# A change to a kernel

A Trainium2 kernel in raw Bass. Each change is traced through the code before it is run; then its result is given, and at the end why.

## The inputs

From the reference program:

~~~python
D_MODEL = 1024
BATCH = 1
SEQ = 512
DEPTH = 1
CHUNK = 64
EPS = 1e-6
FOX_HEADS = 8
FOX_DH = 64
Q_BLOCK = 128
GDN_HEADS = 4
GDN_DK = 128
GDN_DV = 128
CONV_W = 4
PEER_HEADS = 8
N_KEYS = 128
N_EXPERTS = N_KEYS * N_KEYS
PEER_DQ = 256
PEER_TOPK = 16
PEER_BLOCK = 128
FOX_W = FOX_HEADS * FOX_DH
GDN_KW = GDN_HEADS * GDN_DK
GDN_VW = GDN_HEADS * GDN_DV
SPLITS = (FOX_W, FOX_W, FOX_W, FOX_HEADS, GDN_KW, GDN_KW, GDN_VW, GDN_VW, GDN_HEADS, GDN_HEADS, D_MODEL, D_MODEL)
IN_W = sum(SPLITS)
kernel_name = "hybrid_fox_gdn_peer_block"
_drawn_inputs = setup_inputs
def setup_inputs(seed: int = 0) -> dict:
    key = jax.random.key(seed)
    ks = jax.random.split(key, 24)
    f32 = jnp.float32
    D = D_MODEL
    def nrm(k, shape, scale):
        return jax.random.normal(k, shape, f32) * scale
    def gain(k, shape):
        return 1.0 + 0.01 * jax.random.normal(k, shape, f32)
    dt = jnp.exp(jax.random.uniform(ks[9], (DEPTH, GDN_HEADS), f32, math.log(1e-3), math.log(0.1)))
    return {
        "x": nrm(ks[0], (BATCH, SEQ, D), 1.0),
        "c": nrm(ks[1], (BATCH, D), 1.0),
        "w_ada": nrm(ks[2], (DEPTH, D, 6 * D), 0.5 * D ** -0.5),
        "b_ada": nrm(ks[3], (DEPTH, 6 * D), 0.02),
        "g_pre_mix": gain(ks[4], (DEPTH, D)),
        "g_post_mix": gain(ks[5], (DEPTH, D)),
        "w_in": nrm(ks[6], (DEPTH, D, IN_W), D ** -0.5),
        "b_fgate": 3.0 + 0.1 * jax.random.normal(ks[7], (DEPTH, FOX_HEADS), f32),
        "fox_w_o": nrm(ks[8], (DEPTH, FOX_W, D), FOX_W ** -0.5),
        "conv_w": nrm(ks[10], (DEPTH, CONV_W, 2 * GDN_KW + GDN_VW), CONV_W ** -0.5),
        "a_log": jnp.log(jax.random.uniform(ks[11], (DEPTH, GDN_HEADS), f32, 1.0, 16.0)),
        "dt_bias": dt + jnp.log(-jnp.expm1(-dt)),
        "gdn_norm_w": gain(ks[12], (DEPTH, GDN_DV)),
        "gdn_w_o": nrm(ks[13], (DEPTH, GDN_VW, D), GDN_VW ** -0.5),
        "b_branch_gate": nrm(ks[14], (DEPTH, 2, D), 0.02),
        "w_out": nrm(ks[15], (DEPTH, D, D), D ** -0.5),
        "g_pre_ffn": gain(ks[16], (DEPTH, D)),
        "g_post_ffn": gain(ks[17], (DEPTH, D)),
        "peer_w_query": nrm(ks[18], (DEPTH, D, PEER_HEADS * PEER_DQ), D ** -0.5),
        "peer_keys1": nrm(ks[19], (DEPTH, N_KEYS, PEER_DQ // 2), (PEER_DQ // 2) ** -0.5),
        "peer_keys2": nrm(ks[20], (DEPTH, N_KEYS, PEER_DQ // 2), (PEER_DQ // 2) ** -0.5),
        "peer_u": nrm(ks[21], (DEPTH, N_EXPERTS, D), D ** -0.5),
        "peer_v": nrm(ks[22], (DEPTH, N_EXPERTS, D), D ** -0.5),
    }
def setup_inputs(seed=0):
    import zlib
    import numpy as np
    out = dict(_drawn_inputs(seed))
    spreads = {}
    factors = {'g_pre_mix': 2.699,
     'g_post_mix': 3.088,
     'gdn_norm_w': 3.849,
     'b_branch_gate': 3.715,
     'g_post_ffn': 8.0}
    for name, (base, spread) in spreads.items():
        noise = np.random.default_rng([zlib.crc32(name.encode()), seed]).standard_normal(out[name].shape)
        drawn = base * np.exp(spread * noise) if base else spread * noise
        out[name] = __import__('jax').numpy.asarray(drawn.astype(out[name].dtype))
    for name, factor in factors.items():
        out[name] = (out[name] * factor).astype(out[name].dtype)
    return out
~~~

## The kernel

This version passes the check below. Parts that the changes do not touch are left out, as marked.

~~~python
from contextlib import ExitStack
import numpy as np
import concourse.bass as bass
from concourse import mybir
P = 128
D = 1024
KD = D // P
S = 512
NT = S // P
HS = S // 2
HT = NT // 2
FH, FDH = 8, 64
GH = 4
CH = 64
CONV = 4
PH = 8
NK = 128
TOPK = 16
EPS = 1e-6
# ... lines 20 to 25 left out
NDG = 4
LAG = (2, 2)
# ... lines 28 to 34 stand in the diff
N_F = 12
N_MIX = 3 * KD
N_ROW = 4 * KD
N_OUT = KD
N_Q = 16
W_COL = 0
W_CONV = W_COL + N_COL
W_GZ = W_CONV + N_CONV
W_F = W_GZ + N_GZ
W_ROW = W_F + N_F
# ... lines 45 to 58 left out
def deltanet_stages(u):
# ... lines 60 to 64 left out
        for n in (2 * g, 2 * g + 1):
            out += [(("ws", n), 0.9), (("os", n), 1.8)]
# ... lines 67 to 73 stand in the diff
def last_stages(u):
    out = [(("onorm", u), 1.8)]
# ... lines 76 to 88 stand in the diff
    return sum(added_by_pe(m) for m in range(n))
PE_FIRST = count_pe(NEXP)
# ... lines 91 to 97 left out
def build_order():
    order = []
# ... lines 100 to 106 stand in the diff
    cut = [stage for stage, _ in last].index(("sc", 0, 0)) + 1
    now(last[:cut])
# ... lines 109 to 142 left out
}
def jobs_of(stage):
# ... lines 145 to 150 stand in the diff
        out += [("PT", u, n - 2)] if 2 <= n < FH * HT + 2 else []
        return out + ([("O", u, (n - 3) // HT)] if n >= 3 and (n - 3) % HT == 0 else [])
# ... lines 153 to 156 left out
    if name == "out":
        u, half, c = a
# ... lines 159 to 165 left out
def psum_jobs(order):
    table, used, turn = {}, [0] * 8, 0
    for item in order:
        if item[0] != "pe":
            continue
        for job in jobs_of(item[1:]):
# ... lines 172 to 176 left out
            used[bank] += 1
# ... lines 178 to 185 stand in the diff
    with ctx:
        def sb(name, shape, dt=F32):
            return ctx.enter_context(nc.sbuf_tensor(name, shape, dt))
        def sem(name):
            return ctx.enter_context(nc.semaphore(name))
        ident = sb("ident", [P, P])
        ones = sb("ones", [P, P])
# ... lines 193 to 197 left out
        eps = sb("eps", [P, 1])
# ... lines 199 to 206 stand in the diff
        scale1 = sb("scale1", [P, KD])
        shift1 = sb("shift1", [P, KD])
        stat = sb("stat", [P, 56])
# ... lines 210 to 212 left out
        X = sb("X", [P, NT, D])
        mods = sb("mods", [P, 4, D])
        H2 = sb("H2", [P, NT, D])
# ... lines 216 to 218 left out
        kaug = sb("kaug", [P, FH, S])
        qaug = sb("qaug", [P, FH, HS])
        Vr = sb("Vr", [P, NT, S])
        gT = sb("gT", [P, N_CONV, HS])
        gzT = sb("gzT", [P, GH, HS])
        OT = sb("OT", [P, NT, HS])
        OBT = sb("OBT", [P, GH, HS])
        scores0 = sb("scores0", [P, HEADS, 2 * NK])
        FT = sb("FT", [P, 4, S])
        St = sb("St", [P, S])
        diag = sb("diag", [P, NDG, P])
        work = sb("work", [P, 2, 2 * NK])
# ... lines 231 to 238 left out
        dots = [sb(f"dots{p}", [P, TOPK]) for p in range(2)]
        acts = [sb(f"acts{p}", [P, TOPK]) for p in range(2)]
# ... lines 241 to 249 left out
        high = X[:, HT:NT, :].rearrange("p a (b t) -> p (a b) t", t=HS)
        Z, T1, T2, T3, T4 = (high[:, n, :] for n in range(5))
        CF = T3
        wsm = X[:, HT:NT, :].rearrange("p a d -> p (a d)")[:, 5 * HS:5 * HS + KD * 68].rearrange(
            "p (k m) -> p k m", k=KD)
        wsm_in = FT[:, 3, 0:KD * 16]
        sq = FT[:, :, :].rearrange("p a (b t) -> p (a b) t", b=2)
# ... lines 257 to 264 stand in the diff
            [kaug[:, t, :] for t in range(FH)] + [Vr[:, t, :] for t in range(NT)]
            + [qaug[:, 2 * t:2 * t + 2, :].rearrange("p a b -> p (a b)") for t in range(4)]
# ... lines 267 to 276 left out
        def bank(job):
            return PS[:, jobs[job][0], :]
# ... lines 279 to 284 left out
        x_landed = sem("x_landed")
        x2_landed = sem("x2_landed")
# ... lines 287 to 289 left out
        small_landed = sem("small_landed")
        aug_landed = sem("aug_landed")
        out_landed = sem("out_landed")
        pool_chain = sem("pool_chain")
        consts_ready = sem("consts_ready")
# ... lines 295 to 305 stand in the diff
        rows_ready = sem("rows_ready")
        cum_ready = sem("cum_ready")
# ... lines 308 to 322 left out
        ob_ready = sem("ob_ready")
# ... lines 324 to 329 stand in the diff
        top_ready = sem("top_ready")
        gate_ready = sem("gate_ready")
        dot_ready = sem("dot_ready")
        gelu_ready = sem("gelu_ready")
# ... lines 334 to 346 left out
        def wait_full(eng, job):
            eng.wait_ge(full[jobs[job][0]], jobs[job][1])
        def wait_free(eng, job):
            eng.wait_ge(free[jobs[job][0]], jobs[job][1])
        def frees(ins, job):
            ins.then_inc(free[jobs[job][0]], 1)
        def bcast(ap, n):
            return ap.unsqueeze(2).to_broadcast([ap.shape[0], ap.shape[1], n])
        def heads(ap):
            return ap.rearrange("p (h m) -> p h m", h=GH)
        def mid(ap, n):
            return ap.unsqueeze(1).to_broadcast([ap.shape[0], n, ap.shape[1]])
# ... lines 359 to 375 left out
        def _(sp):
# ... lines 377 to 390 left out
            sp.dma_start(hT[:, :, :], x_cols[1]).then_inc(xc_landed, 16)
# ... lines 392 to 398 left out
            for i in range(NT):
                sp.wait_ge(fin_ready, i + 1)
                sp.dma_start(out[i], X[:, i, :]).then_inc(out_landed, 16)
            sp.wait_ge(out_landed, 16 * NT)
        @block.gpsimd
        def _(pool):
            n_chain = [0]
            def link(ins):
# ... lines 407 to 412 stand in the diff
            pool.dma_start(convw[:, :, :], conv_cols).then_inc(small_landed, 16)
            link(pool.memset(small_b[:, :], 0.0))
# ... lines 415 to 426 stand in the diff
            link(pool.affine_select(out=blk, in_=blk, compare_op=ALU.is_ge, fill=0.0,
                                    base=0, pattern=[[-CH, P // CH], [0, CH]], channel_multiplier=1))
            link(pool.affine_select(out=near[:, :], in_=ones[:, :], compare_op=ALU.is_gt, fill=0.0,
                                    base=0, pattern=[[1, P]], channel_multiplier=-1))
            blk = near[:, :].rearrange("p (b i) -> p b i", i=16)
            link(pool.affine_select(out=blk, in_=blk, compare_op=ALU.is_ge, fill=0.0,
                                    base=0, pattern=[[-16, P // 16], [0, 16]], channel_multiplier=1))
# ... lines 434 to 445 left out
            pool.wait_ge(small_landed, 7 * 16)
            win = wsm_in.rearrange("p (k m) -> p k m", k=KD)
            link(pool.tensor_copy(wsm[:, :, 0:8], win[:, :, 0:8]))
# ... lines 449 to 454 stand in the diff
                    in_offset=bass.IndirectOffsetOnAxis(ap=idx_sb[p][:, k:k + 1], axis=0),
# ... lines 456 to 462 left out
            for n in range(NEXP + V_BEHIND):
                if n < NEXP:
# ... lines 465 to 467 left out
                    if n >= U_SLOTS[0]:
                        pool.wait_ge(dot_ready, n + 1 - U_SLOTS[0])
# ... lines 470 to 488 left out
            with pool.Fori(1, HEADS // 2) as b:
                for p in range(2):
                    head = b * 2 + (HEADS + p)
                    pool.wait_ge(idx_ready, head + 1)
                    pool.sem_inc(seen_pool, 1)
                    for k in range(0, TOPK, 2):
                        pool.wait_ge(dot_ready, head * TOPK + (k + 2 - U_SLOTS[1]))
                        pool.sem_inc(seen_pool, 1)
# ... lines 497 to 499 left out
                        pool.sem_inc(seen_pool, 1)
# ... lines 501 to 503 left out
        def _(act):
            n_chain = [0]
            def link(ins):
                n_chain[0] += 1
                ins.then_inc(act_chain, 1)
# ... lines 509 to 518 stand in the diff
                    act.activation(sq[:, k, :], hT[:, k, :], ACT.Square).then_inc(sq_ready, 1)
            def norm(u):
# ... lines 521 to 523 left out
                act.wait_ge(mod_cols, 2)
                for k in range(KD):
                    act.wait_ge(root_ready, KD * u + k + 1)
                    act.activation(hT[:, k, :], hT[:, k, :], ACT.Identity, bias=shift1[:, k:k + 1],
                                   scale=scale1[:, k:k + 1]).then_inc(h_ready, 1)
            def conv_silu_of(u, c):
                act.wait_ge(conv_ready, N_CONV * u + c + 1)
# ... lines 531 to 566 left out
                def stage(u, c):
                    wait_full(act, (which, u, c))
                    ps = bank((which, u, c))
                    span = cols(u)
                    act.mul(dst[0:FDH, 2 * c, span], ps[0:FDH, 0:HS], scale)
                    frees(act.mul(dst[0:FDH, 2 * c + 1, span], ps[FDH:P, 0:HS], scale), (which, u, c))
                return stage
            def fv(u, c):
                wait_full(act, ("fv", u, c))
# ... lines 576 to 597 stand in the diff
                      ("cols", u))
# ... lines 599 to 602 left out
            def att(u, n):
                if n < FH * HT:
                    act.wait_ge(smax_ready, FH * HT * u + n + 1)
# ... lines 606 to 627 left out
                def stage(g):
                    for job, name in pairs:
                        wait_full(act, (job, g))
                        frees(act.copy(dn[g // HT][name], bank((job, g))), (job, g))
# ... lines 632 to 644 left out
            def onorm(u):
                for j in range(2):
                    wait_full(act, ("oss", u, j))
                    frees(act.activation(dn[u][("u", "w")[j]], bank(("oss", u, j)), ACT.Sqrt, bias=eps[:, 0:1],
                                         scale=1.0 / P), ("oss", u, j))
            def gated(which, n):
# ... lines 651 to 665 stand in the diff
                                        accum_out=stat[:, 8 + 2 * t + half:9 + 2 * t + half]))
                link(act.activation(stat[:, 16 + t:17 + t], stat[:, 8 + 2 * t:9 + 2 * t], ACT.Identity,
# ... lines 668 to 677 stand in the diff
                    wait_full(act, ("h2T", t, half))
                    frees(act.copy(hT[:, 4 * half:4 * half + 4, i * P:(i + 1) * P],
# ... lines 680 to 687 left out
            def gate_exp(n, p):
                act.wait_ge(top_ready, n + 1)
                act.activation(gate[p][:, 0:TOPK], tops[p][:, :], ACT.Exp, bias=gate[p][:, TOPK:TOPK + 1],
                               accum_out=gate[p][:, TOPK + 1:TOPK + 2]).then_inc(gate_ready, 1)
# ... lines 692 to 697 stand in the diff
                act.mul(PS[:, BANK_Y + 1, :], nothing, 0.0).then_inc(y_zero, 1)
            def keep(t, static):
                if static:
                    act.wait_ge(y_whole, t + 1)
                    row = H2[:, t, :]
                else:
                    act.wait_ge(e_free, (t + 1) * (PH * TOPK) + LATER)
                    act.sem_inc(seen_act, 1)
                    row = H2[:, bass.ds(t, 1), :].rearrange("p a b -> p (a b)")
                act.copy(row[:, 0:S], PS[:, BANK_Y, :])
                act.copy(row[:, S:D], PS[:, BANK_Y + 1, :]).then_inc(y_out, 1)
                act.wait_ge(y_out, t + 1)
                if not static:
                    act.sem_inc(seen_act, 1)
            def root(t, static):
                if t if static else True:
                    act.wait_ge(fss_ready, t)
                if not static:
                    act.sem_inc(seen_act, 1)
                row = H2[:, t, :] if static else H2[:, bass.ds(t, 1), :].rearrange("p a b -> p (a b)")
                act.activation(flat[:, 0:D], row, ACT.Square, accum_out=stat[:, 32:33]).then_inc(fsq_ready, 1)
                act.wait_ge(fsq_ready, t + 1)
                if not static:
                    act.sem_inc(seen_act, 1)
                elif t:
                    act.wait_ge(fin_ready, t)
                act.activation(stat[:, 36:37], stat[:, 32:33], ACT.Sqrt, bias=eps[:, 0:1],
                               scale=1.0 / D).then_inc(fss_ready, 1)
            def sums(t):
                if t:
                    keep(t - 1, True)
# ... lines 729 to 748 stand in the diff
            for t in range(HT):
# ... lines 750 to 762 left out
        def _(dve):
            n_chain = [0]
            def link(ins):
# ... lines 766 to 807 stand in the diff
                dve.tensor_tensor_scan(CF[0:FH, :], scan_a[0:FH, :], T2[0:FH, :], carry[:, 0:1] if u else 0.0,
                                       ALU.mult, ALU.add).then_inc(cum_ready, 1)
                dve.wait_ge(cum_ready, 3 * u + 1)
# ... lines 811 to 818 stand in the diff
                link(dve.scalar_tensor_tensor(out=T2[a0:a1, :], in0=Z[a0:a1, :], scalar=0.0, in1=T1[a0:a1, :],
                                              op0=ALU.max, op1=ALU.add))
                link(dve.tensor_scalar(T2[a0:a1, :], T2[a0:a1, :], small_b[a0:a1, 2:3], -1.0, ALU.mult, ALU.mult))
                dve.tensor_tensor_scan(T3[a0:a1, :], scan_a[a0:a1, :], T2[a0:a1, :], 0.0, ALU.mult,
                                       ALU.add).then_inc(g_ready, 1)
                dve.wait_ge(g_ready, 2 * u + 1)
                g3 = T3[a0:a1, :].rearrange("p (n i) -> p n i", i=CH)
# ... lines 826 to 831 stand in the diff
            def conv(u, c):
                wait_free(dve, ("conv", u, c))
# ... lines 834 to 853 left out
                    dve.tensor_reduce(stat[:, n % 2:n % 2 + 1], bank(("S", u, n))[:, 0:w], AX.X, ALU.max,
                                      negate=True).then_inc(smax_ready, 1)
# ... lines 856 to 913 left out
                def stage(g):
                    t = dn[g // HT][name]
                    wait_full(dve, (job, g))
                    frees(dve.tensor_tensor(out=t, in0=bank((job, g)), in1=t, op=ALU.add), (job, g))
                    wait_free(dve, (job, g))
# ... lines 919 to 944 left out
            def onorm(u):
                for j in range(2):
# ... lines 947 to 952 left out
                    dve.tensor_tensor(out=o, in0=o, in1=gzT[:, 2 * j:2 * j + 2, :].rearrange("p a t -> p (a t)"),
                                      op=ALU.mult).then_inc(ob_ready, 2)
            def yab(u, c):
                wait_full(dve, ("yab", u, c))
                wait_free(dve, ("ga", u, c))
                wait_free(dve, ("gb", u, c))
                if c or u:
                    dve.wait_ge(mix_ready, KD * u + c)
                frees(dve.tensor_tensor(out=FT[:, 1, :], in0=bank(("yab", u, c)), in1=FT[:, 0, :], op=ALU.mult),
                      ("yab", u, c))
                wait_free(dve, ("yab", u, c))
# ... lines 964 to 987 stand in the diff
                dve.wait_ge(h2_ready, t + 1)
# ... lines 989 to 1077 left out
            def finish(t, at_t):
                dve.wait_ge(fss_ready, t + 1)
                chain(dve.reciprocal(stat[:, 44:45], stat[:, 36:37]))
                chain(dve.scalar_tensor_tensor(out=at_t(H2), in0=at_t(H2), scalar=stat[:, 44:45],
                                               in1=mods[:, 3, :], op0=ALU.mult, op1=ALU.mult))
# ... lines 1083 to 1094 stand in the diff
            for j in range(N_Q // 2):
# ... lines 1096 to 1119 left out
        def _(pe):
            n_w = [0]
            def weights(n, u=0):
                use = n_w[0]
                assert USES[use] == n and (use >= N_W) == (u == 1)
                n_w[0] += 1
                pe.wait_ge(w_landed[use % RING], 16 * (use // RING + 1))
                return ring[:, use % RING, :, :]
            def past(ins, first):
                if first and n_w[0] > 1:
                    ins.then_inc(w_used, 1)
            def begin(job):
                b, n = jobs[job]
                if n > 1:
                    pe.wait_ge(free[b], n - 1)
# ... lines 1135 to 1164 stand in the diff
                    ins = pe.matmul(ps[0:68, 0:HS], wsm[:, k, :], hT[:, k, :], start=(k == 0), stop=(k == KD - 1))
                done(ins, ("small", u))
# ... lines 1167 to 1172 left out
                def stage(u, c):
                    w = weights(base(c), u)
                    ps = begin((name, u, c))
                    done(project(w, ps[:, 0:HS], hT), (name, u, c))
# ... lines 1177 to 1190 left out
            def cols(u):
                pe.wait_ge(rows_ready, 3 * (u + 1))
                ps = begin(("cols", u))
                for i in range(HT):
                    ins = pe.transpose(ps[:, i * P:(i + 1) * P], R[:, i * P:(i + 1) * P], ident[:, :])
# ... lines 1196 to 1202 stand in the diff
                if n < FH * HT:
# ... lines 1204 to 1209 left out
                if 2 <= n < FH * HT + 2:
                    t = HT * u + unit(n - 2)[1]
                    pe.wait_ge(pn_ready, FH * HT * u + n - 1)
# ... lines 1213 to 1372 left out
            def x1(u, i):
                t = HT * u + i
                pe.wait_ge(h2_ready, t + 1)
                for half in range(2):
                    ps = begin(("h2T", t, half))
                    for k in range(4):
                        ins = pe.transpose(ps[:, k * P:(k + 1) * P],
                                           H2[:, t, half * S + k * P:half * S + (k + 1) * P], ident[:, :])
                    done(ins, ("h2T", t, half))
# ... lines 1382 to 1406 left out
            def expert(h, k):
# ... lines 1408 to 1415 left out
                if h % PH == PH - 1 and k == TOPK - 1:
                    pe.wait_ge(vec_used, n + 1 - count_pe(n + 1))
                    for half in range(2):
                        ins = pe.matmul(PS[:, BANK_Y + half, :], ident[:, :],
                                        vec_sum[h // PH][:, half * S:(half + 1) * S],
# ... lines 1421 to 1427 stand in the diff
                ("pe", "att"): att, ("pe", "spread"): spread, ("pe", "kv"): kv_, ("pe", "kk"): kk_,
# ... lines 1429 to 1437 left out
            with pe.Fori(HT, NT) as t:
                pe.wait_ge(y_zero, t + 1)
                pe.sem_inc(seen_pe, 1)
# ... lines 1441 to 1449 left out
def kernel(x, c, w_ada, b_ada, g_pre_mix, g_post_mix, w_in, b_fgate, fox_w_o, conv_w, a_log, dt_bias,
# ... lines 1451 to 1458 left out
    def cols(v):
        return np.asarray(v).reshape(-1, P).T
    wi = np.asarray(w_in)[0]
    cut = np.cumsum([0, 512, 512, 512, FH, 512, 512, 512, 512, GH, GH, D, D])
    fq, fk, fv, f, gq, gk, gv, gz, beta, decay, ga, gb = (wi[:, a:b] for a, b in zip(cut[:-1], cut[1:]))
    ada = np.asarray(w_ada)[0]
    mix = np.stack([tiles(ga), tiles(gb), np.concatenate([tiles(fox_w_o[0]), tiles(gdn_w_o[0])], axis=2)], axis=1)
    w_tiles = np.concatenate([
        tiles(ada[:, 0:2 * D]), tiles(gq), tiles(gk), tiles(gv), tiles(gz), tiles(fq), tiles(fk), tiles(fv),
        tiles(ada[:, 2 * D:6 * D]), mix.reshape(3 * KD, P, D), tiles(w_out[0]), tiles(peer_w_query[0])], axis=0)
    small = np.concatenate([f, beta, decay], axis=1).reshape(KD, P, 16).transpose(1, 0, 2).reshape(P, KD * 16)
    bias = np.asarray(b_ada)[0]
    arrays = {
        "x_rows": np.asarray(x)[0].reshape(NT, P, D).transpose(1, 0, 2),
        "x_cols": np.asarray(x)[0].T.reshape(KD, P, 2, HS).transpose(2, 1, 0, 3),
        "c_cols": cols(c),
# ... lines 1475 to 1484 stand in the diff
        "peer_v": np.asarray(peer_v)[0],
# ... lines 1486 to 1493 left out
    hybrid_block(nc, out=out, **args)
    return run(nc, [fed], core_ids=[0]).results[0]["out_x"].reshape(1, S, D)
~~~

## The check

Each version is built for the chip and then run in the instruction-level simulator with its race detector on. The run must end, and the outputs must be finite and agree with the reference within bounds. A version can fail by a data race, a semaphore race, a deadlock, NaN or inf, wrong values, a read of memory that it has not written, or a refusal by the build. The simulator fills memory that was never written with NaN and refuses most reads of bytes that still belong to an earlier tile.

## Change 1, to the kernel above

~~~diff
--- before.py
+++ after.py
@@ -28,7 +28,7 @@
 PE_LAG = 3
 HEADS = HT * PH
 NEXP = HEADS * TOPK
-VEC_K = (1, 3, 5, 7, 9, 11, 13, 15)
+VEC_K = (1, 3, 6, 9, 11, 14)
 N_COL = 2 * KD
 N_CONV = 12
 N_GZ = 4
@@ -67,7 +67,9 @@
     return out
 def first_stages(u):
     out = [(("norm", u), 3.4), (("small", u), 3.4)]
-    out += [(("conv", u, c), 3.4) for c in range(N_CONV)] + [(("gz", u, c), 3.4) for c in range(N_GZ)]
+    convs = [(("conv", u, c), 3.4) for c in range(N_CONV)]
+    out += convs[0:2] + [(("small1", u), 0.0)] + convs[2:4] + [(("small2", u), 0.0)] + convs[4:]
+    out += [(("gz", u, c), 3.4) for c in range(N_GZ)]
     out += [(("unit", u, j), 0.9) for j in range(4)]
     out += [((w, u, c), 3.4) for w in ("fq", "fk", "fv") for c in range(4)]
     return out + [(("cols", u), 0.2)]
@@ -76,13 +78,15 @@
     for c in range(KD):
         out += [(("ga", u, c), 3.4), (("gb", u, c), 3.4), (("yab", u, c), 3.4)]
     out += [(("out", u, half, c), 3.4) for half in range(2) for c in range(4)]
+    for step in ("mixed", "added", "squared", "modulated"):
+        out += [((step, u, i), 2.5) for i in range(HT)]
     out += [(("x1", u, i), 0.5) for i in range(HT)]
     out += [(("qy", u, 0), 6.8)]
     for j in range(N_Q // 2):
         out += ([(("qy", u, j + 1), 6.8)] if j + 1 < N_Q // 2 else []) + [(("sc", u, j), 1.8)]
     return out
 def mod_stages():
-    return [x for m in range(N_ROW // 4) for x in ((("mod", m), 2.0), (("modx", m), 0.9))]
+    return [(("row", c), 6.8) for c in range(N_ROW // 4)]
 def added_by_pe(n):
     return n % TOPK not in VEC_K
 def count_pe(n):
@@ -100,7 +104,7 @@
     def now(stages):
         for stage, _ in stages:
             order.extend([("pe",) + stage, ("post",) + stage])
-    now([(("ada_col",), 0)])
+    now([(("ada_col", c), 0) for c in range(N_COL // 4)])
     now(first_stages(0))
     now(woven(woven(attention_stages(0), deltanet_stages(0)), mod_stages()))
     last = last_stages(0)
@@ -145,6 +149,8 @@
     name, *a = stage
     if name == "norm":
         return [("xsq", *a)]
+    if name in ("small1", "small2", "mixed", "added", "squared", "modulated"):
+        return []
     if name == "att":
         u, n = a
         out = [("S", u, n)] if n < FH * HT else []
@@ -178,8 +184,8 @@
             assert job not in table
             table[job] = (bank, used[bank])
     return table
-def hybrid_block(nc, x_rows, x_cols, c_cols, w_tiles, w_small, b_small, ada_cols, gains_cols,
-                 conv_cols, keys_t, peer_u, peer_v, out):
+def hybrid_block(nc, x_rows, x_cols, c_cols, w_tiles, w_small, b_small, ada_cols, ada_rows, gains_cols,
+                 gain_rows, conv_cols, keys_t, peer_u, peer_v, out):
     order = build_order()
     jobs = psum_jobs(order)
     ctx = ExitStack()
@@ -199,8 +205,9 @@
         scan_a = sb("scan_a", [68, HS])
         silu_c = sb("silu_c", [P, KD])
         small_b = sb("small_b", [P, 4])
-        bcol = sb("bcol", [P, N_COL + N_ROW])
-        gcols = sb("gcols", [P, 6 * KD + 1])
+        bcol = sb("bcol", [P, N_COL])
+        gcols = sb("gcols", [P, 3 * KD + 1])
+        mcol = sb("mcol", [P, N_COL])
         convw = sb("convw", [P, N_CONV, CONV])
         tails = sb("tails", [P, N_CONV, CONV - 1])
         keys = sb("keys", [P, 2, NK])
@@ -257,8 +264,8 @@
         flat = FT[:, :, :].rearrange("p a t -> p (a t)")
         pads = [flat[:, n * 260:n * 260 + HS + CONV - 1] for n in range(2)]
         mixT = qaug[:, :, :]
-        mod_diag = work[:, :, :].rearrange("p a b -> p (a b)")
-        mod_col = stat[:, 48:52]
+        silu_cb = Vr[:, HT:NT, :].rearrange("p a (k m) -> p (a k) m", m=P)
+        grow = scores0[:, 0:12, :].rearrange("p (a b) k -> p a (b k)", a=3)
         vec_sum = (H2[:, NT - 1, :], scores0[:, 0:4, :].rearrange("p a b -> p (a b)"))
         space = (
             [tile[:, t * S:(t + 1) * S] for tile in own for t in range(2)],
@@ -295,11 +302,14 @@
         act_chain = sem("act_chain")
         dve_chain = sem("dve_chain")
         silu_ready = sem("silu_ready")
-        mod_diag_ready = sem("mod_diag_ready")
+        silub_ready = sem("silub_ready")
+        base_ready = sem("base_ready")
+        rows_landed = sem("rows_landed")
         sq_ready = sem("sq_ready")
         mod_cols = sem("mod_cols")
         root_ready = sem("root_ready")
         h_ready = sem("h_ready")
+        abs_ready = sem("abs_ready")
         ln_ready = sem("ln_ready")
         g_ready = sem("g_ready")
         gexp_ready = sem("gexp_ready")
@@ -324,6 +334,7 @@
         sig_used = sem("sig_used")
         mix_ready = sem("mix_ready")
         mroot_ready = sem("mroot_ready")
+        xroot_ready = sem("xroot_ready")
         x1_ready = sem("x1_ready")
         h2_ready = sem("h2_ready")
         idx_ready = sem("idx_ready")
@@ -407,6 +418,12 @@
                 n_chain[0] += 1
                 ins.then_inc(pool_chain, 1)
                 pool.wait_ge(pool_chain, n_chain[0])
+            link(pool.memset(ones[:, :], 1.0))
+            link(pool.memset(ident[:, :], 0.0))
+            link(pool.affine_select(out=ident[:, :], in_=ident[:, :], compare_op=ALU.not_equal, fill=1.0,
+                                    base=0, pattern=[[-1, P]], channel_multiplier=1))
+            link(pool.memset(eps[:, :], EPS))
+            pool.sem_inc(base_ready, 1)
             pool.dma_start(wsm_in, w_small).then_inc(small_landed, 16)
             pool.dma_start(bcol[:, :], ada_cols).then_inc(small_landed, 16)
             pool.dma_start(gcols[:, :], gains_cols).then_inc(small_landed, 16)
@@ -415,12 +432,6 @@
             pool.dma_start(small_b[0:FH, 0:1], b_small[0:FH, :]).then_inc(small_landed, 16)
             pool.dma_start(small_b[64:64 + GH, 0:1], b_small[FH:FH + GH, :]).then_inc(small_landed, 16)
             pool.dma_start(small_b[64:64 + GH, 1:2], b_small[FH + GH:FH + 2 * GH, :]).then_inc(small_landed, 16)
-            pool.dma_start(X[:, 0:HT, :], x_rows[:, 0:HT, :]).then_inc(x_landed, 16)
-            link(pool.memset(ones[:, :], 1.0))
-            link(pool.memset(eps[:, :], EPS))
-            link(pool.memset(ident[:, :], 0.0))
-            link(pool.affine_select(out=ident[:, :], in_=ident[:, :], compare_op=ALU.not_equal, fill=1.0,
-                                    base=0, pattern=[[-1, P]], channel_multiplier=1))
             link(pool.affine_select(out=causal[:, :], in_=ones[:, :], compare_op=ALU.is_ge, fill=0.0,
                                     base=0, pattern=[[1, P]], channel_multiplier=-1))
             blk = causal[:, :].rearrange("p (b i) -> p b i", i=CH)
@@ -449,6 +460,10 @@
             link(pool.tensor_copy(wsm[:, :, 32:36], win[:, :, 8:12]))
             link(pool.tensor_copy(wsm[:, :, 64:68], win[:, :, 12:16]))
             pool.sem_inc(consts_ready, 1)
+            pool.dma_start(mods[:, :, :].rearrange("p a b -> p (a b)"),
+                           ada_rows.partition_broadcast(P)).then_inc(rows_landed, 16)
+            pool.dma_start(grow.rearrange("p a b -> p (a b)"), gain_rows.partition_broadcast(P)).then_inc(rows_landed, 16)
+            pool.dma_start(X[:, 0:HT, :], x_rows[:, 0:HT, :]).then_inc(x_landed, 16)
             def gather(table, p, k, slot, landed):
                 pool.indirect_dma_start(
                     out=slot, out_offset=None, in_=table,
@@ -509,10 +524,11 @@
                 act.wait_ge(act_chain, n_chain[0])
             act.wait_ge(c_landed, 16)
             act.activation(silu_c[:, :], silu_c[:, :], ACT.Silu).then_inc(silu_ready, 1)
-            act.wait_ge(consts_ready, 1)
-            def modx(m):
-                wait_full(act, ("modx", m))
-                frees(act.copy(mods[:, m // 2, (m % 2) * S:(m % 2 + 1) * S], bank(("modx", m))), ("modx", m))
+            act.wait_ge(silu_ready, 1)
+            act.wait_ge(base_ready, 1)
+            for k in range(KD):
+                ins = act.mul(silu_cb[:, k, :], ones[:, :], silu_c[:, k:k + 1])
+            ins.then_inc(silub_ready, 1)
             def squares(u):
                 act.wait_ge(xc_landed, 16 * (u + 1))
                 for k in range(KD):
@@ -576,22 +592,21 @@
                 frees(act.copy(Vr[:, HT * u:HT * u + HT, c * P:(c + 1) * P],
                                bank(("fv", u, c))[:, 0:HS].rearrange("p (i m) -> p i m", i=HT)), ("fv", u, c))
             def small(u):
-                wait_free(act, ("small", u))
-                link(act.activation(T1[0:68, :], Z[0:68, :], ACT.Abs))
+                act.wait_ge(abs_ready, u + 1)
                 link(act.activation(T1[0:68, :], T1[0:68, :], ACT.Exp, scale=-1.0))
-                link(act.activation(T1[0:68, :], T1[0:68, :], ACT.Ln, bias=ones[0:68, 0:1]))
                 link(act.activation(T2[32:32 + GH, :], Z[32:32 + GH, :], ACT.Exp, scale=-1.0))
                 if not u:
                     link(act.activation(small_b[64:64 + GH, 2:3], small_b[64:64 + GH, 1:2], ACT.Exp))
+                link(act.activation(T1[0:68, :], T1[0:68, :], ACT.Ln, bias=ones[0:68, 0:1]))
                 act.sem_inc(ln_ready, 1)
-                act.wait_ge(cum_ready, 3 * (u + 1))
-                for h in range(FH):
-                    act.dma_start(qaug[64:65, h, :], CF[h:h + 1, :]).then_inc(aug_landed, 16)
-                    act.dma_start(kaug[65:66, h, HS * u:HS * (u + 1)], CF[32 + h:33 + h, :]).then_inc(aug_landed, 16)
+            def small2(u):
                 act.wait_ge(g_ready, 2 * (u + 1))
                 act.activation(T4[32:32 + GH, :], T3[64:64 + GH, :], ACT.Exp).then_inc(gexp_ready, 1)
                 act.copy(R[0:GH, :], T3[64:64 + GH, :]).then_inc(rows_ready, 1)
                 act.activation(R[96:96 + GH, :], T4[64:64 + GH, :], ACT.Exp, scale=-1.0).then_inc(rows_ready, 1)
+                act.wait_ge(cum_ready, 3 * (u + 1))
+                act.dma_start(qaug[64:65, :, :], CF[0:FH, :]).then_inc(aug_landed, 16)
+                act.dma_start(kaug[65:66, :, HS * u:HS * (u + 1)], CF[32:32 + FH, :]).then_inc(aug_landed, 16)
             def cols(u):
                 wait_full(act, ("cols", u))
                 frees(act.copy(rcols[:, :, :], bank(("cols", u))[:, 0:HT * P].rearrange("p (i m) -> p i m", i=HT)),
@@ -651,15 +666,15 @@
                 def stage(u, c):
                     if c >= 1 and n == 0:
                         act.wait_ge(sig_used, KD * u + c)
+                    if u and c == 1 and n == 0:
+                        act.wait_ge(ob_ready, GH * (u + 1))
+                        act.dma_start(X[:, HT:NT, :], x_rows[:, HT:NT, :]).then_inc(x2_landed, 16)
                     wait_full(act, (which, u, c))
                     frees(act.activation(FT[:, 0, n * HS:(n + 1) * HS], bank((which, u, c))[:, 0:HS], ACT.Sigmoid,
                                          bias=gcols[:, KD * (n + 1) + c:KD * (n + 1) + c + 1]), (which, u, c))
                 return stage
-            def x1(u, i):
+            def mixed(u, i):
                 t = HT * u + i
-                if i == 0 and u:
-                    act.wait_ge(ob_ready, GH * (u + 1))
-                    act.dma_start(X[:, HT:NT, :], x_rows[:, HT:NT, :]).then_inc(x2_landed, 16)
                 for half in range(2):
                     wait_full(act, ("mix", t, half))
                     link(act.activation(FT[:, 0, :], bank(("mix", t, half)), ACT.Square,
@@ -668,10 +683,12 @@
                                     bias=stat[:, 9 + 2 * t:10 + 2 * t]))
                 act.activation(stat[:, 20 + t:21 + t], stat[:, 16 + t:17 + t], ACT.Sqrt, bias=eps[:, 0:1],
                                scale=1.0 / D).then_inc(mroot_ready, 1)
+            def squared(u, i):
+                t = HT * u + i
                 act.wait_ge(x1_ready, t + 1)
                 link(act.activation(flat[:, 0:D], X[:, t, :], ACT.Square, accum_out=stat[:, 24 + t:25 + t]))
                 act.activation(stat[:, 28 + t:29 + t], stat[:, 24 + t:25 + t], ACT.Sqrt, bias=eps[:, 0:1],
-                               scale=1.0 / D).then_inc(mroot_ready, 1)
+                               scale=1.0 / D).then_inc(xroot_ready, 1)
             def h2_turned(u, i):
                 t = HT * u + i
                 for half in range(2):
@@ -692,6 +709,11 @@
             def gelu(head, p, k):
                 act.wait_ge(dot_ready, head * TOPK + (k + 1))
                 act.activation(acts[p][:, k:k + 1], dots[p][:, k:k + 1], ACT.Gelu).then_inc(gelu_ready, 1)
+            def gelu_pair(h, k):
+                if k % 2:
+                    act.wait_ge(dot_ready, h * TOPK + k + 1)
+                    act.activation(acts[h % 2][:, k - 1:k + 1], dots[h % 2][:, k - 1:k + 1],
+                                   ACT.Gelu).then_inc(gelu_ready, 2)
             def clear():
                 nothing = ones[:, 0:1].to_broadcast([P, S])
                 act.mul(PS[:, BANK_Y, :], nothing, 0.0)
@@ -729,20 +751,19 @@
                 clear()
             follow({
                 ("post", "norm"): norm, ("pe", "norm"): squares, ("post", "conv"): conv, ("post", "gz"): gz,
-                ("post", "modx"): modx,
                 ("post", "unit"): unit_root, ("post", "fq"): pair_rows("fq", qaug, lambda u: slice(0, HS), FDH ** -0.5),
                 ("post", "fk"): pair_rows("fk", kaug, lambda u: slice(HS * u, HS * (u + 1)), 1.0),
-                ("post", "fv"): fv, ("post", "small"): small, ("post", "cols"): cols, ("post", "att"): att,
+                ("post", "fv"): fv, ("post", "small"): small, ("post", "small2"): small2, ("post", "cols"): cols, ("post", "att"): att,
                 ("post", "spread"): spread, ("post", "kv"): kv_, ("post", "turn"): evac(("D", "DD"), ("E", "E")),
                 ("post", "sq2"): evac(("D2", "A"), ("N2", "B")), ("post", "sq4"): evac(("D4", "DD"), ("N4", "N")),
                 ("post", "sq8"): evac(("D8", "A")), ("post", "wmq"): evac(("W", "B"), ("M", "DD")),
                 ("post", "m2"): evac(("M2", "A")), ("post", "tt"): evac(("TT", "ET")),
                 ("post", "uw"): evac(("u", "u"), ("wT", "w")), ("post", "os"): os_, ("post", "onorm"): onorm,
-                ("post", "ga"): gated("ga", 0), ("post", "gb"): gated("gb", 1), ("pe", "x1"): x1,
+                ("post", "ga"): gated("ga", 0), ("post", "gb"): gated("gb", 1), ("post", "mixed"): mixed, ("post", "squared"): squared,
                 ("post", "x1"): h2_turned, ("post", "qy"): qy, ("post", "sc"): sc,
                 "sums": sums, "choose_all": lambda h: gate_exp(h, h % 2),
                 "choose": lambda h, part: gate_exp(h, h % 2) if part == 3 else None,
-                "expert": lambda h, k: gelu(h, h % 2, k),
+                "expert": gelu_pair,
             })
             keep(HT - 1, True)
             clear()
@@ -766,42 +787,46 @@
                 n_chain[0] += 1
                 ins.then_inc(dve_chain, 1)
                 dve.wait_ge(dve_chain, n_chain[0])
-            dve.wait_ge(consts_ready, 1)
-            def ada_col():
-                job = ("ada_col",)
-                wait_full(dve, job)
-                dve.wait_ge(small_landed, 7 * 16)
-                dve.tensor_tensor(out=shift1[:, :], in0=bank(job)[:, 0:KD], in1=bcol[:, 0:KD],
-                                  op=ALU.add).then_inc(mod_cols, 1)
-                frees(dve.tensor_tensor(out=scale1[:, :], in0=bank(job)[:, KD:2 * KD], in1=bcol[:, KD:2 * KD],
-                                        op=ALU.add), job)
-                wait_free(dve, job)
-                dve.scalar_tensor_tensor(out=scale1[:, :], in0=scale1[:, :], scalar=1.0, in1=gcols[:, 0:KD],
-                                         op0=ALU.add, op1=ALU.mult).then_inc(mod_cols, 1)
-            def mod(m):
-                q = m // 2
-                wait_full(dve, ("mod", m))
-                frees(dve.tensor_tensor(out=mod_col, in0=bank(("mod", m))[:, 0:4],
-                                        in1=bcol[:, N_COL + 4 * m:N_COL + 4 * m + 4], op=ALU.add), ("mod", m))
-                wait_free(dve, ("mod", m))
+            dve.wait_ge(base_ready, 1)
+            def ada_col(c):
+                wait_full(dve, ("ada_col", c))
+                for j in range(4):
+                    ins = dve.scalar_tensor_tensor(out=diag[:, j, :], in0=bank(("ada_col", c))[:, j * P:(j + 1) * P],
+                                                   scalar=1.0, in1=ident[:, :], op0=ALU.mult, op1=ALU.mult,
+                                                   accum_out=mcol[:, 4 * c + j:4 * c + j + 1])
+                frees(ins, ("ada_col", c))
+                wait_free(dve, ("ada_col", c))
+                if 4 * (c + 1) == N_COL:
+                    dve.wait_ge(small_landed, 7 * 16)
+                    link(dve.tensor_tensor(out=mcol[:, :], in0=mcol[:, :], in1=bcol[:, :], op=ALU.add))
+                    dve.tensor_copy(shift1[:, :], mcol[:, 0:KD]).then_inc(mod_cols, 1)
+                    dve.scalar_tensor_tensor(out=scale1[:, :], in0=mcol[:, KD:2 * KD], scalar=1.0, in1=gcols[:, 0:KD],
+                                             op0=ALU.add, op1=ALU.mult).then_inc(mod_cols, 1)
+            def row(c):
+                if c == 0:
+                    dve.wait_ge(rows_landed, 32)
+                wait_full(dve, ("row", c))
+                q, hs = c // 2, slice((c % 2) * S, (c % 2 + 1) * S)
+                m = mods[:, q, hs]
+                frees(dve.tensor_tensor(out=m, in0=bank(("row", c)), in1=m, op=ALU.add), ("row", c))
+                wait_free(dve, ("row", c))
                 if q != 1:
-                    g0 = 3 * KD + 1 + (q + 1) // 2 * KD + 4 * (m % 2)
-                    link(dve.scalar_tensor_tensor(out=mod_col, in0=mod_col, scalar=(1.0 if q == 2 else 0.0),
-                                                  in1=gcols[:, g0:g0 + 4], op0=ALU.add, op1=ALU.mult))
-                if m:
-                    wait_full(dve, ("modx", m - 1))
-                dve.tensor_tensor(out=heads(mod_diag), in0=mid(ident[:, :], 4), in1=bcast(mod_col, P),
-                                  op=ALU.mult).then_inc(mod_diag_ready, 1)
-                dve.wait_ge(mod_diag_ready, m + 1)
+                    link(dve.scalar_tensor_tensor(out=m, in0=m, scalar=(1.0 if q == 2 else 0.0),
+                                                  in1=grow[:, (q + 1) // 2, hs], op0=ALU.add, op1=ALU.mult))
             def norm(u):
                 wait_free(dve, ("xsq", u))
                 link(dve.reciprocal(T1, T1))
                 for k in range(KD):
                     dve.tensor_tensor(out=hT[:, k, :], in0=hT[:, k, :], in1=T1, op=ALU.mult).then_inc(root_ready, 1)
             def small(u):
+                dve.wait_ge(consts_ready, 1)
                 wait_full(dve, ("small", u))
                 frees(dve.tensor_scalar(Z[0:68, :], bank(("small", u))[0:68, 0:HS], small_b[0:68, 0:1], None,
                                         ALU.add), ("small", u))
+                wait_free(dve, ("small", u))
+                dve.scalar_tensor_tensor(out=T1[0:68, :], in0=Z[0:68, :], scalar=-1.0, in1=Z[0:68, :], op0=ALU.mult,
+                                         op1=ALU.max).then_inc(abs_ready, 1)
+            def small1(u):
                 dve.wait_ge(ln_ready, u + 1)
                 link(dve.tensor_scalar(T2[0:FH, :], Z[0:FH, :], 0.0, None, ALU.min))
                 link(dve.tensor_tensor(out=T2[0:FH, :], in0=T2[0:FH, :], in1=T1[0:FH, :], op=ALU.subtract))
@@ -811,8 +836,6 @@
                 if not u:
                     link(dve.tensor_copy(carry[:, :], CF[0:FH, HS - 1:HS]))
                 dve.tensor_scalar(CF[32:32 + FH, :], CF[0:FH, :], -1.0, None, ALU.mult).then_inc(cum_ready, 1)
-                dve.memset(qaug[64:66, :, :], 1.0)
-                dve.memset(kaug[64:66, :, HS * u:HS * (u + 1)], 1.0).then_inc(cum_ready, 1)
                 link(dve.tensor_scalar(T2[32:32 + GH, :], T2[32:32 + GH, :], 1.0, None, ALU.add))
                 link(dve.reciprocal(R[32:32 + GH, :], T2[32:32 + GH, :]))
                 a0, a1 = 64, 64 + GH
@@ -826,6 +849,10 @@
                 dve.tensor_tensor(out=T4[a0:a1, :].rearrange("p (n i) -> p n i", i=CH), in0=g3,
                                   in1=g3[:, :, CH - 1:CH].to_broadcast([GH, HS // CH, CH]),
                                   op=ALU.subtract).then_inc(g_ready, 1)
+            def small2(u):
+                if not u:
+                    dve.memset(kaug[64:66, :, :], 1.0)
+                dve.memset(qaug[64:66, :, :], 1.0).then_inc(cum_ready, 1)
                 dve.wait_ge(gexp_ready, u + 1)
                 dve.tensor_tensor(out=R[64:64 + GH, :], in0=R[32:32 + GH, :], in1=T4[32:32 + GH, :],
                                   op=ALU.mult).then_inc(rows_ready, 1)
@@ -964,24 +991,26 @@
                 dve.sem_inc(sig_used, 1)
                 dve.tensor_tensor(out=mixT[:, c, :], in0=FT[:, 1, 0:HS], in1=FT[:, 1, HS:S],
                                   op=ALU.add).then_inc(mix_ready, 1)
-            def x1(u, i):
+            def added(u, i):
                 t = HT * u + i
                 dve.wait_ge(mix_ready, KD * (u + 1))
-                if not t:
-                    wait_free(dve, ("modx", N_ROW // 4 - 1))
-                dve.wait_ge(mroot_ready, 2 * t + 1)
-                link(dve.reciprocal(stat[:, 40:41], stat[:, 20 + t:21 + t]))
+                dve.wait_ge(mroot_ready, t + 1)
+                r = stat[:, 40 + t:41 + t]
+                link(dve.reciprocal(r, stat[:, 20 + t:21 + t]))
                 for half in range(2):
                     hs = slice(half * S, (half + 1) * S)
-                    frees(dve.scalar_tensor_tensor(out=H2[:, t, hs], in0=bank(("mix", t, half)), scalar=stat[:, 40:41],
+                    frees(dve.scalar_tensor_tensor(out=H2[:, t, hs], in0=bank(("mix", t, half)), scalar=r,
                                                    in1=mods[:, 0, hs], op0=ALU.mult, op1=ALU.mult), ("mix", t, half))
                 wait_free(dve, ("mix", t, 0))
                 wait_free(dve, ("mix", t, 1))
                 dve.wait_ge(x2_landed if u else x_landed, 16)
                 dve.tensor_tensor(out=X[:, t, :], in0=X[:, t, :], in1=H2[:, t, :], op=ALU.add).then_inc(x1_ready, 1)
-                dve.wait_ge(mroot_ready, 2 * t + 2)
-                link(dve.reciprocal(stat[:, 41:42], stat[:, 28 + t:29 + t]))
-                link(dve.scalar_tensor_tensor(out=H2[:, t, :], in0=X[:, t, :], scalar=stat[:, 41:42], in1=mods[:, 2, :],
+            def modulated(u, i):
+                t = HT * u + i
+                dve.wait_ge(xroot_ready, t + 1)
+                r = stat[:, 16 + t:17 + t]
+                link(dve.reciprocal(r, stat[:, 28 + t:29 + t]))
+                link(dve.scalar_tensor_tensor(out=H2[:, t, :], in0=X[:, t, :], scalar=r, in1=mods[:, 2, :],
                                               op0=ALU.mult, op1=ALU.mult))
                 dve.tensor_tensor(out=H2[:, t, :], in0=H2[:, t, :], in1=mods[:, 1, :],
                                   op=ALU.add).then_inc(h2_ready, 1)
@@ -1083,12 +1112,13 @@
                 dve.tensor_tensor(out=at_t(X), in0=at_t(X), in1=at_t(H2), op=ALU.add).then_inc(fin_ready, 1)
                 dve.drain()
             follow({
-                ("post", "ada_col"): ada_col, ("post", "mod"): mod, ("post", "norm"): norm, ("post", "small"): small,
+                ("post", "ada_col"): ada_col, ("post", "row"): row, ("post", "norm"): norm, ("post", "small"): small,
+                ("post", "small1"): small1, ("post", "small2"): small2,
                 ("post", "conv"): conv, ("post", "unit"): unit_norm, ("post", "att"): att, ("post", "spread"): spread,
                 ("post", "kv"): kv_, ("post", "kk"): kk_, ("post", "sq4"): add_to("Y1", "Y"),
                 ("post", "sq8"): add_to("Y2", "Y"), ("post", "inv"): add_to("Y3", "Y"), ("post", "wmq"): wmq,
                 ("post", "c"): add_to("C", "C"), ("post", "ws"): ws, ("post", "os"): os_, ("post", "onorm"): onorm,
-                ("post", "yab"): yab, ("pe", "x1"): x1,
+                ("post", "yab"): yab, ("post", "added"): added, ("post", "modulated"): modulated,
                 "choose_all": choose_all, "choose": choose_first,
                 "gates": lambda h: gates(h, h % 2), "expert": expert,
             })
@@ -1135,30 +1165,28 @@
                 return PS[:, b, :]
             def done(ins, job):
                 ins.then_inc(full[jobs[job][0]], 1)
-            def columns(ps, base, n):
-                for c in range(n):
-                    w = weights(base + c)
-                    for k in range(KD):
-                        ins = pe.matmul(ps[:, c:c + 1], w[:, k, :], silu_c[:, k:k + 1], start=(k == 0),
-                                        stop=(k == KD - 1))
-                        past(ins, k == 0)
-                return ins
-            def ada_col():
-                pe.wait_ge(silu_ready, 1)
-                done(columns(begin(("ada_col",)), W_COL, N_COL), ("ada_col",))
-            def mod(m):
-                done(columns(begin(("mod", m)), W_ROW + 4 * m, 4), ("mod", m))
-            def modx(m):
-                pe.wait_ge(mod_diag_ready, m + 1)
-                done(pe.matmul(begin(("modx", m)), ones[:, :], mod_diag, start=True, stop=True), ("modx", m))
+            def modulation(name, base):
+                def stage(c):
+                    if name == "ada_col" and c == 0:
+                        pe.wait_ge(silub_ready, 1)
+                    ps = begin((name, c))
+                    for j in range(4):
+                        w = weights(base + 4 * c + j)
+                        for k in range(KD):
+                            ins = pe.matmul(ps[:, j * P:(j + 1) * P], silu_cb[:, k, :], w[:, k, :],
+                                            start=(k == 0), stop=(k == KD - 1))
+                            past(ins, k == 0)
+                    done(ins, (name, c))
+                return stage
             def norm(u):
-                pe.wait_ge(consts_ready, 1)
+                pe.wait_ge(base_ready, 1)
                 ps = begin(("xsq", u))
                 for k in range(KD):
                     pe.wait_ge(sq_ready, KD * u + k + 1)
                     ins = pe.matmul(ps[:, 0:HS], ones[:, :], sq[:, k, :], start=(k == 0), stop=(k == KD - 1))
                 done(ins, ("xsq", u))
             def small(u):
+                pe.wait_ge(consts_ready, 1)
                 ps = begin(("small", u))
                 for k in range(KD):
                     pe.wait_ge(h_ready, KD * u + k + 1)
@@ -1196,7 +1224,7 @@
                 done(ins, ("cols", u))
             def att(u, n):
                 if n == 0:
-                    pe.wait_ge(aug_landed, 2 * FH * 16 * (u + 1))
+                    pe.wait_ge(aug_landed, 2 * 16 * (u + 1))
                     for c in range(4):
                         for which in ("fq", "fk", "fv"):
                             wait_free(pe, (which, u, c))
@@ -1421,7 +1449,8 @@
                                         start=False, stop=False, skip_group_check=True)
                     ins.then_inc(y_whole, 1)
             follow({
-                ("pe", "ada_col"): ada_col, ("pe", "mod"): mod, ("pe", "modx"): modx, ("pe", "norm"): norm, ("pe", "small"): small,
+                ("pe", "ada_col"): modulation("ada_col", W_COL), ("pe", "row"): modulation("row", W_ROW),
+                ("pe", "norm"): norm, ("pe", "small"): small,
                 ("pe", "conv"): projection("conv", lambda c: W_CONV + c), ("pe", "gz"): projection("gz", lambda c: W_GZ + c),
                 ("pe", "unit"): unit_norm, ("pe", "fq"): projection("fq", lambda c: W_F + c),
                 ("pe", "fk"): projection("fk", lambda c: W_F + 4 + c), ("pe", "fv"): fv, ("pe", "cols"): cols,
@@ -1475,10 +1504,11 @@
         "w_tiles": w_tiles,
         "w_small": small,
         "b_small": np.concatenate([np.asarray(b_fgate)[0], np.asarray(dt_bias)[0], np.asarray(a_log)[0]]).reshape(-1, 1),
-        "ada_cols": cols(bias),
+        "ada_cols": cols(bias[0:2 * D]),
+        "ada_rows": bias[2 * D:6 * D],
         "gains_cols": np.concatenate([cols(g_pre_mix), cols(np.asarray(b_branch_gate)[0, 0]),
-                                      cols(np.asarray(b_branch_gate)[0, 1]), cols(gdn_norm_w),
-                                      cols(g_post_mix), cols(g_pre_ffn), cols(g_post_ffn)], axis=1),
+                                      cols(np.asarray(b_branch_gate)[0, 1]), cols(gdn_norm_w)], axis=1),
+        "gain_rows": np.concatenate([np.asarray(g_post_mix)[0], np.asarray(g_pre_ffn)[0], np.asarray(g_post_ffn)[0]]),
         "conv_cols": np.asarray(conv_w)[0].T.reshape(N_CONV, P, CONV).transpose(1, 0, 2),
         "keys_t": np.stack([np.asarray(peer_keys1)[0].T, np.asarray(peer_keys2)[0].T], axis=1),
         "peer_u": np.asarray(peer_u)[0],
~~~

### Trace

1. Hunks in order.
 - `VEC_K` shrinks to 6 entries.
 - `first_stages` adds `small1` and `small2` between convs. `last_stages` adds four post-mix steps. `mod_stages` becomes 4-tile `row` stages, and `ada_col` splits into 4.
 - `jobs_of` returns no banks for the new names.
 - `bcol` and `gcols` shrink and `mcol` [128,16] is new. `silu_cb` lies in `Vr[:, HT:NT]` and `grow` in `scores0[:, 0:12]`.
 - New semaphores: `silub_ready`, `base_ready`, `rows_landed`, `abs_ready`, `xroot_ready`.
 - Pool: `ones`, `ident` and `eps` are made first, then `base_ready` is raised. The row DMAs and the X load move after `consts_ready`.
 - ACT: the wait on `consts_ready` is replaced by one on `base_ready`. `silu_cb` is filled, `small` is split, the aug DMAs are merged, the x2 load moves into `gated`, and gelus are paired.
 - DVE: `ada_col` and `row` are rewritten, `small` is split in three, `x1` in two.
 - PE: `modulation` replaces `columns`; the aug count becomes 32 per half.
 - Host: row arrays are added.

2. `silu_cb`: 2 rows of 512 make 8 × 128, matching `silu_cb[:, k, :]` for k = 0..7. ACT writes it from `ones` after `base_ready` and from `silu_c` after `silu_ready`. PE waits for `silub_ready` at `ada_col` c = 0. Do later `fv` writes for u = 1 hit it while `row` still reads? `row` is woven before `last_stages(0)`, and `fv(1)` copies only after `wait_full`, which a later PE matmul raises. The tensor page says MATMULs end in program order, so that reuse is ordered.

3. `modulation`: c = 0..3, j = 0..3 uses tiles 0..15 for `ada_col`; `row` c = 0..7 uses 32 tiles, equal to `N_ROW`. Each job covers 4 × 128 = 512 fp32, one bank. Each j finishes all its k before the next `start`, so clearing the bank's bits costs nothing: no open group is lost. In `ada_col`, diagonal extraction multiplies by `ident` and sums into `mcol[:, 4c+j]`: column 15 last. Its first reader of `ident` waits on `base_ready`, after the linked affine_select. That closes.

4. `rows_landed`: two DMAs of 16 and one wait for 32, the full total, so no partial count satisfies it. `grow` is 12 × 256 = 3072 = 3 × 1024; `(q + 1) // 2` gives 0, 1, 2 for q = 0, 2, 3, matching the host order. `scores0` is refilled at `sc`, which descends from `h2_ready`, itself after DVE's `row`. Other uses of `scores0` are in left-out lines.

5. `small_landed`: `wsm_in`, `bcol`, `gcols`, `convw`, and three `small_b` loads make seven; the wait of 7*16 holds.

6. The removed `act.wait_ge(consts_ready, 1)`: what did it protect? Constants first. `squares` uses no bias constant. `eps` and `ones` are covered by `base_ready`. PE's `norm` uses `ones`, also covered. `small` on PE and DVE regains `consts_ready`, on PE for `wsm`.

7. It also protected memory. The staging buffer is `wsm_in = FT[:, 3, 0:KD * 16]`, that is FT row 3, columns 0..127. The squares go to `sq = FT[:, :, :].rearrange("p a (b t) -> p (a b) t", b=2)`, eight slices of 256 columns. Slice k is FT row k // 2, half k % 2, so `sq[:, 6, :]` is FT row 3, columns 0..255. It overlaps `wsm_in` wholly.

8. Who touches those bytes, and when? Pool issues `pool.dma_start(wsm_in, w_small)` after `pool.sem_inc(base_ready, 1)`. Later it waits for `small_landed` 112 and reads `win[:, :, 0:8]`, `8:12` and `12:16` by `tensor_copy` into `wsm`, and only then raises `consts_ready`. ACT passes `c_landed`, `silu_ready` and `base_ready`, runs eight small `act.mul`s, then enters `squares(0)`: `act.wait_ge(xc_landed, 16 * (u + 1))`, then `act.activation(sq[:, k, :], hT[:, k, :], ACT.Square)`, k = 0..7.

9. Does any edge place k = 6 after Pool's copies? `base_ready` precedes even the issue of the `wsm_in` DMA. `c_landed`, `silu_ready` and `xc_landed` concern other transfers or ACT itself. ACT has no handler for `ada_col`, and `norm` is the first entry it serves. Its wait on `consts_ready` is the removed line, and `squares` is printed whole. DVE and PE waits on `consts_ready` come later, at `small`, and PE's `norm` now waits only for `base_ready`. No edge exists.

10. So three pairs are unordered: the DMA's write against ACT's write of `sq[:, 6, :]`, Pool's reads against that write, and PE's read of `sq[:, 6, :]` against the DMA. If ACT's squares land before the copies, `wsm` holds squares instead of weights; if the DMA lands after them, the norm's sum is wrong. The semaphore values cannot exclude either.

11. Remaining places. `cum_ready` per half: scan, negation, memset, still 3. `aug_landed`: two DMAs of 16, wait 32. The merged source is [8, 256] against a [1, 8, 256] destination: 2048 elements each; the Trainium skill does not say whether the builder takes unequal ranks. `mroot_ready` and `xroot_ready` each count t + 1 and match. `stat[40 + t]` ends at 43, short of `finish`'s 44. `stat[16 + t]` is rewritten by DVE only after `xroot_ready`, past ACT's reading of it. `abs_ready` is raised once per half after Z is complete via `wait_free`. `gelu_pair` adds 2 at odd k, keeping 16 per head.

12. The x2 load now sits at `ga` c = 1 for u = 1, behind `ob_ready` 8. It shows no fault in the printed lines.

13. Weighing: the unordered FT row 3 access arises at the start of every run and does not depend on values, so a race detector should report it before any output comparison. Corrupt small projections would be the alternative symptom, and a rank refusal for the aug DMA is a lesser possibility. The forecast is a data race on `FT[:, 3, 0:128]`.

Verdict before the run: it fails with a data race (chance of passing: 5 in 100).

### Result

The version failed with a data race.

~~~text
RaceCondition: Single-core race (core 0)
WRITE(FT) without proper synchronization with prior op WRITE(FT) that updates small_landed to 16, but this WRITE only waited on small_landed >= 0. The prior op is SDMA packets on SWDGE queue 0 (qPoolDynamic) engines 0,1,2,3,4,5,6,7,8,9,10,11,12,13,14,15 (#0 on engine 0).
Prior Instruction I-222 :  PL DMACopy out=[dt.float32@FT_set+1536:[[2048, 128], [1, 128]]] in=[dt.float32@in_w_small_set:[[128, 128], [1, 128]]] queue=qPoolDynamic mode=Copy oob_is_err=True cce_op=AluOpType.bypass single_packet=False ant_dge_precooked=False  update:S[small_landed]+=16
Current Instruction I-2938 : ACT Activation out=[dt.float32@FT_set+1536:[[2048, 128], [1, 256]]] in=[dt.float32@hT_set+1536:[[2048, 128], [1, 256]], 0, 1, 0] func=ActivationFunctionType.Square  update:S[sq_ready]++1
~~~

## Trying a fix

Steps 7 to 9 found it: the current write, `FT_set+1536` with 256 columns, is `sq[:, 6, :]`, and the prior write, 128 columns at the same offset, is `wsm_in`. ACT waited on `small_landed >= 0`. One repair is to order slice 6 after Pool's copies, which `consts_ready` signals.

~~~diff
--- before.py
+++ after.py
@@ -533,4 +533,6 @@
                 act.wait_ge(xc_landed, 16 * (u + 1))
                 for k in range(KD):
+                    if k == 6:
+                        act.wait_ge(consts_ready, 1)
                     act.activation(sq[:, k, :], hT[:, k, :], ACT.Square).then_inc(sq_ready, 1)
             def norm(u):
~~~

Pool raises `consts_ready` after the wait for `small_landed` 112 and the linked copies out of `wsm_in`, so the write of slice 6 follows the DMA and its readers. Slices 0 to 5 and 7 miss those 128 columns. No count changes, and Pool's printed lines before that increment wait on nothing from ACT, so no cycle appears. The main risk is a second race hidden by this one, likely in left-out uses of `scores0`, `diag` or `mods`; passing still looks more probable. Chance of passing: 73 in 100.

The patched version passed the check.

The pass confirms that holding slice 6 for `consts_ready` removes the race without a deadlock; the patched version was not run on a chip. The patch cures the fault. Slices 6 and 7 again wait for Pool's set-up, as does PE's sum over them, while slices 0 to 5 keep the early start. Moving `wsm_in` off FT would keep all eight early, if the chosen bytes are free then.

## Why change 1 failed

Only a DMA's full completion count shows that its data has landed; the Trainium skill's page "DMA: Bandwidth & Descriptors" gives the rule. Before the change, `act.wait_ge(consts_ready, 1)` ahead of the squares gave ACT that edge through Pool, which had waited for the full count and finished its copies. A chip would be exposed too: nothing orders the DMA or Pool's copies against ACT, so `wsm` or the sum of squares could be wrong; not run.

The trace in hindsight. The forecast was right. Steps 7 to 9 decided it, by mapping `sq[:, 6, :]` onto `wsm_in` and finding no edge; the message names that pair. Step 10's further pairs, Pool's reads and PE's read, follow from the same missing edge and are not named. Its two outcomes are put too flatly: `wsm` takes squares only where they land after the DMA and before Pool's copies, and the sum is spoiled only where the DMA lands after the squares and before PE reads them.

Step 4 left other uses of `scores0` to left-out lines. Step 11 left open whether the [8, 256] source against the [1, 8, 256] destination is accepted: the patched version keeps it and passes, so the builder and simulator take it. The pass also bears out steps 11 and 12 on the counts and the x2 load, in the simulator. No second fault was claimed, and none showed.

To carry over. When an early wait on a constants semaphore is swapped for an earlier one, list every buffer the old wait covered, including staging buffers that alias scratch, and check that each later writer of those bytes, and each later reader of what the old wait had made ready, still has an edge.
